# A change to a kernel

A Trainium2 kernel in Tile. Each change is traced through the code before it is run; then its result is given, and at the end why.

## The inputs

From the reference program:

~~~python
D_MODEL = 1024
BATCH = 1
SEQ = 256
DEPTH = 2
HEAD_DIM = 64
ROPE_THETA = 10000.0
GRID_W = 64
Q_BLOCK = 128
EPS = 1e-6
NEG_INF = -1e30
DA_HEADS = 4
GQ_HEADS = 8
GQ_KV = 2
DIL_GROUPS = ((128, 1), (512, 4), (2048, 16))
DIL_HEADS = 8
WIN_BLOCK = 64
NA_HEADS = 8
NA_ROWS = 8
NA_COLS = 16
NA_QC = 16
NA_KC_BLK = NA_QC + NA_COLS
N_BRANCH = 4
BRANCH_W = 512
D_FF = 2816
CONV_W = 3
A_QK = DA_HEADS * 2 * HEAD_DIM
A_V = DA_HEADS * 2 * HEAD_DIM
B_Q = GQ_HEADS * HEAD_DIM
B_KV = GQ_KV * HEAD_DIM
C_QKV = len(DIL_GROUPS) * DIL_HEADS * HEAD_DIM
D_QKV = NA_HEADS * HEAD_DIM
GATE_W = N_BRANCH * D_MODEL
PART_SIZES = (A_QK, A_QK, A_V, B_Q, B_KV, B_KV, C_QKV, C_QKV, C_QKV, D_QKV, D_QKV, D_QKV, GATE_W)
N_IN = sum(PART_SIZES)
kernel_name = 'hybrid_gated_mixer_encoder'
_drawn_inputs = setup_inputs
def setup_inputs(seed: int = 0) -> dict:
    key = jax.random.key(seed)
    ks = jax.random.split(key, 16)
    def nrm(k, shape, scale):
        return jax.random.normal(k, shape, jnp.float32) * scale
    return {
        'x': nrm(ks[0], (BATCH, SEQ, D_MODEL), 1.0),
        'norm1_g': 1.0 + nrm(ks[1], (DEPTH, D_MODEL), 0.02),
        'w_in': nrm(ks[2], (DEPTH, D_MODEL, N_IN), D_MODEL ** -0.5),
        'qk_g': 1.0 + nrm(ks[3], (DEPTH, N_BRANCH, 2, HEAD_DIM), 0.02),
        'lam': nrm(ks[4], (DEPTH, 4, HEAD_DIM), 0.1),
        'subln_g': 1.0 + nrm(ks[5], (DEPTH, 2 * HEAD_DIM), 0.02),
        'rpb': nrm(ks[6], (DEPTH, NA_HEADS, 2 * NA_ROWS - 1, 2 * NA_COLS - 1), 0.1),
        'w_branch': nrm(ks[7], (DEPTH, N_BRANCH, BRANCH_W, D_MODEL), BRANCH_W ** -0.5),
        'w_out': nrm(ks[8], (DEPTH, D_MODEL, D_MODEL), D_MODEL ** -0.5),
        'norm2_g': 1.0 + nrm(ks[9], (DEPTH, D_MODEL), 0.02),
        'w_up': nrm(ks[10], (DEPTH, D_MODEL, 2 * D_FF), D_MODEL ** -0.5),
        'conv_w': nrm(ks[11], (DEPTH, CONV_W, 2 * D_FF), CONV_W ** -0.5),
        'conv_b': nrm(ks[12], (DEPTH, 2 * D_FF), 0.02),
        'w_down': nrm(ks[13], (DEPTH, D_FF, D_MODEL), D_FF ** -0.5),
    }
def setup_inputs(seed=0):
    import zlib
    import numpy as np
    out = dict(_drawn_inputs(seed))
    spreads = {}
    factors = {'qk_g': 3.715, 'subln_g': 4.483, 'rpb': 4.034, 'norm2_g': 2.8, 'conv_b': 2.818}
    for name, (base, spread) in spreads.items():
        noise = np.random.default_rng([zlib.crc32(name.encode()), seed]).standard_normal(out[name].shape)
        drawn = base * np.exp(spread * noise) if base else spread * noise
        out[name] = jnp.asarray(drawn.astype(out[name].dtype))
    for name, factor in factors.items():
        out[name] = (out[name] * factor).astype(out[name].dtype)
    return out
~~~

## The kernel

This version passes the check below.

~~~python
import math
from contextlib import ExitStack
import numpy as np
import concourse.bass as bass
import concourse.tile as tile
from concourse import mybir
from concourse.masks import make_identity
F32 = mybir.dt.float32
F32R = mybir.dt.float32r
AF = mybir.ActivationFunctionType
ALU = mybir.AluOpType
AX = mybir.AxisListType
DM = 1024
S = 256
DEPTH = 2
HD = 64
DFF = 2816
N_IN = 12544
EPS = 1e-6
BIG = 1e30
AQ, AK, AV, BQ, BKV, CQ, CK, CV, DQ, DK, DV, GATES = (
    0, 512, 1024, 1536, 2048, 2304, 3840, 5376, 6912, 7424, 7936, 8448)
MA, MB, MC, MD = range(4)
LOAD_AHEAD = 3
def constants():
    i = np.arange(256)
    tok = 64 * (i % 4) + 4 * (i // 4 % 16) + i // 64
    tile_tok = tok.reshape(2, 128).T
    def angles(pos, dim):
        inv = np.float32(10000.0) ** (-(np.arange(0, dim, 2, dtype=np.float32) / np.float32(dim)))
        return (pos.astype(np.float32)[..., None] * inv.astype(np.float32)).astype(np.float32)
    def half_split(a):
        c, s = np.cos(a), np.sin(a)
        return np.concatenate([c, c], -1), np.concatenate([-s, s], -1)
    rope = np.zeros((128, 2, 2, 2, 64), np.float32)
    rope[:, 0, 0], rope[:, 0, 1] = half_split(angles(tile_tok, 64))
    cr, sr = half_split(angles(tile_tok // 64, 32))
    cc, sc = half_split(angles(tile_tok % 64, 32))
    rope[:, 1, 0] = np.concatenate([cr, cc], -1)
    rope[:, 1, 1] = np.concatenate([sr, sc], -1)
    p = np.arange(128)
    cb = 2 * np.arange(2)[None] + p[:, None] // 64
    c = 16 * cb + p[:, None] // 4 % 4 * 4 + p[:, None] // 16 % 4
    kc = np.clip(16 * cb - 8, 0, 32)[..., None] + np.arange(32)
    start = np.clip(c - 8, 0, 48)[..., None]
    maskd = np.where((kc >= start) & (kc < start + 16), 0.0, BIG).astype(np.float32)
    maskc = np.zeros((128, 2, 384), np.float32)
    cls = p // 4 % 4
    same = np.where(cls[:, None] == cls[None, :64], 0.0, BIG)
    for a in range(2):
        maskc[:, a, :256] = np.where(np.abs(tile_tok[:, a][:, None] - tok[None]) <= 64, 0.0, BIG)
        maskc[:64, a, 320:] = same[:64]
        maskc[64:, a, 256:320] = same[64:]
    perm = np.zeros((128, 128), np.float32)
    perm[64 * (p // 64) + 16 * (3 - p % 4) + 15 - (4 * (p // 4 % 4) + p // 16 % 4), p] = 1.0
    return np.concatenate([rope.reshape(128, -1), maskd.reshape(128, -1), perm], 1), maskc
def half(a, t):
    return a[..., t * 128:(t + 1) * 128]
def four(p):
    return p.rearrange("p (k n) -> p k n", k=4)
class Trunk:
    def __init__(self, tc, ctx, d):
        self.tc, self.nc, self.d = tc, tc.nc, d
        pool = lambda name, bufs, **kw: ctx.enter_context(tc.tile_pool(name=name, bufs=bufs, **kw))
        self.cp = pool("consts", 1)
        self.wp = pool("weights", 5)
        self.ap = pool("acts", 1)
        self.tp = pool("temps", 2)
        self.pp = pool("psum", 1, space=bass.MemoryType.PSUM)
        self.n = 0
        self.pairs = set()
        self.hold = {}
        self.late = set()
        self.jobs = []
        self.sched = {}
    def name(self, s):
        self.n += 1
        return f"{s}_{self.n}"
    def sb(self, pool, tag, shape, dt=F32, bufs=None):
        kw = {} if bufs is None else {"bufs": bufs}
        return pool.tile(shape, dt, tag=tag, name=self.name(tag), **kw)
    def t4(self, shape, dt=F32):
        return self.sb(self.ap, "t4", shape, dt, bufs=14)
    def ps(self, tag, shape=(128, 512)):
        bufs = {"mm": 4, "s": 1, "tp": 2, "o": 1}[tag]
        return self.pp.tile(list(shape), F32, tag=tag, name=self.name(tag), bufs=bufs)
    def small(self, tag, cols, bufs=4):
        return self.sb(self.tp, "sm_" + tag, [128, cols], F32, bufs=bufs)
    def setup(self):
        nc, d = self.nc, self.d
        self.x = self.cp.tile([128, 2, DM], F32, tag="x", name="x")
        self.ident = self.cp.tile([128, 128], F32, tag="ident", name="ident")
        make_identity(nc, self.ident)
        self.mhalf = self.cp.tile([128, 8], F32, tag="mhalf", name="mhalf")
        nc.gpsimd.memset(self.mhalf, -0.5)
        self.cst = self.cp.tile([128, 704], F32, tag="cst", name="cst")
        self.maskc = self.cp.tile([128, 2, 384], F32, tag="maskc", name="maskc")
        self.rope = self.cst[:, :512].rearrange("p (m c t d) -> p m c t d", m=2, c=2, t=2)
        self.maskd = self.cst[:, 512:576].rearrange("p (t k) -> p t k", t=2)
        self.perm = self.cst[:, 576:]
        self.hTh = self.cp.tile([128, 8, S], F32R, tag="hTh", name="hTh")
        self.hTl = self.cp.tile([128, 8, S], F32R, tag="hTl", name="hTl")
        self.tab = self.cp.tile([128, 3, 2, 2, 2, 64], F32, tag="tab", name="tab")
        self.dtab = self.cp.tile([128, 64], F32, tag="dtab", name="dtab")
        self.cwT = self.cp.tile([128, 4, 44], F32, tag="cwT", name="cwT")
    def late_setup(self):
        nc, d = self.nc, self.d
        nc.sync.dma_start(self.cst, d["cst"])
        nc.sync.dma_start(self.maskc, d["maskc"])
    def dram(self, name, offset, ap):
        t = self.d[name]
        return bass.AP(t.tensor, offset, ap)
    def rows(self, name, u, c0, n):
        return self.dram(name, u * DM + c0, [[4 * DM, 16], [64 * DM, 4], [1, n]])
    def load_g(self, l, which):
        g = self.sb(self.cp, "gbc", [128, DM], F32, bufs=1)
        self.nc.sync.dma_start(g, self.dram(which, l * DM, [[0, 128], [1, DM]]))
        return g
    def rsqrt_mean(self, dst, ss, n):
        nc = self.nc
        nc.gpsimd.tensor_scalar(dst, ss, EPS, None, op0=ALU.add)
        nc.gpsimd.tensor_tensor(dst, dst, self.mhalf[:, :n], ALU.pow)
    def prologue(self, l):
        nc = self.nc
        qkg = self.sb(self.cp, "qkg", [128, 4, 2, 64], F32, bufs=1)
        nc.sync.dma_start(qkg, self.dram("qk_g", l * 512, [[0, 128], [1, 512]]))
        lam = self.sb(self.cp, "lam", [128, 4, 64], F32, bufs=1)
        nc.sync.dma_start(lam, self.dram("lam", l * 256, [[0, 128], [1, 256]]))
        self.sg = self.sb(self.cp, "sg", [128, 1], F32, bufs=2)
        nc.sync.dma_start(self.sg, self.dram("subln_g", l * 128, [[1, 128], [1, 1]]))
        self.lambda_init = 0.8 - 0.6 * math.exp(-0.3 * l)
        for m in (MB, MA, MC):
            for k in range(2):
                f = 1.0
                if k == 0:
                    f = -0.125 if m == MC else 0.125
                g = qkg[:, m, k, :]
                for t in range(2):
                    nc.vector.scalar_tensor_tensor(
                        self.tab[:, m, k, 0, t, :], self.rope[:, m % 2, 0, t, :], f, g, op0=ALU.mult, op1=ALU.mult)
                    w = 16 if m == MB else 32
                    v = lambda a: a.rearrange("p (a b w) -> p a b w", b=2, w=w)
                    for b in range(2):
                        nc.vector.scalar_tensor_tensor(
                            v(self.tab[:, m, k, 1, t, :])[:, :, b, :], v(self.rope[:, m % 2, 1, t, :])[:, :, b, :], f,
                            v(g)[:, :, 1 - b, :], op0=ALU.mult, op1=ALU.mult)
        nc.vector.scalar_tensor_tensor(self.dtab, qkg[:, MD, 0, :], -0.125, qkg[:, MD, 1, :], op0=ALU.mult, op1=ALU.mult)
        pr = self.sb(self.tp, "lamp", [128, 2, 64], F32, bufs=1)
        lv = lam.rearrange("p (a b) d -> p a b d", b=2)
        nc.vector.tensor_tensor(pr, lv[:, :, 0, :], lv[:, :, 1, :], ALU.mult)
        s2 = self.small("lam", 2, 2)
        nc.vector.tensor_reduce(s2, pr, AX.X, ALU.add)
        nc.scalar.activation(s2, s2, AF.Exp)
        self.neglam = self.sb(self.cp, "neglam", [128, 1], F32, bufs=2)
        nc.vector.tensor_tensor(self.neglam, s2[:, 1:2], s2[:, 0:1], ALU.subtract)
        nc.vector.tensor_scalar(self.neglam, self.neglam, -self.lambda_init, None, op0=ALU.add)
        nc.vector.tensor_scalar(self.sg, self.sg, 1.0 - self.lambda_init, None, op0=ALU.mult)
    def bias_loads(self, l):
        self.braw = []
        for t in range(2):
            raw = self.t4([128, 8, 125])
            for s in range(2):
                cb = 2 * t + s
                off = l * 3720 + 124 + min(max(16 * cb - 8, 0), 32) - 16 * cb
                for r in range(4):
                    self.nc.sync.dma_start(raw[64 * s + 16 * r:64 * s + 16 * r + 16],
                                           self.dram("rpb", off + 31 * r, [[1, 16], [465, 8], [1, 125]]))
            self.braw.append(raw)
    def neigh_bias(self, slots=None):
        self.G = self.sb(self.ap, "G", [128, 4096], F32, bufs=1)
        self.dbias = self.G[:, :2048].rearrange("p (t h k) -> p t h k", t=2, h=8)
        for i in range(4):
            t, h = i // 2, 4 * (i % 2)
            p = self.ps(("s", "tp", "tp", "o")[i])
            self.nc.tensor.matmul(p[:, :500], self.perm, self.braw[t][:, h:h + 4, :], start=True, stop=True)
            if slots is None:
                self.bias_out(p, t, h)
            else:
                self.at(slots + i, 2, lambda p=p, t=t, h=h: self.bias_out(p, t, h, (self.last_split,)))
    def bias_out(self, p, t, h, after=None):
        base, mb = p[:], self.maskd[:, t, :]
        mk = bass.AP(mb.tensor, mb.offset, [mb.ap[0], (0, 4), (4, 8), (1, 4)])
        for j in range(4):
            rows = bass.AP(base.tensor, base.offset + 125 * j, [base.ap[0], (31, 4), (4, 8), (1, 4)])
            out = self.dbias[:, t, h + j, :].rearrange("p (u c r) -> p r c u", u=4, c=8)
            with self.behind(after):
                self.nc.vector.tensor_tensor(out, mk, rows, ALU.subtract)
    def conv_params(self, l):
        nc = self.nc
        raw = self.t4([44, 4, 128])
        nc.sync.dma_start(raw[:, 0:3, :], self.dram("conv_w", l * 3 * 2 * DFF, [[128, 44], [2 * DFF, 3], [1, 128]]))
        nc.sync.dma_start(raw[:, 3, :], self.dram("conv_b", l * 2 * DFF, [[128, 44], [1, 128]]))
        self.cwraw = raw
    def conv_transpose(self):
        p = self.ps("tp")
        for j in range(4):
            self.nc.tensor.transpose(p[:, j * 44:(j + 1) * 44], self.cwraw[:, j, :], self.ident[:44, :44])
        self.nc.vector.tensor_copy(self.cwT, p[:, :176].rearrange("p (j c) -> p j c", j=4))
    def add_jobs(self, *jobs):
        self.jobs.extend(jobs)
    def load(self, j):
        if j >= len(self.jobs):
            return
        job = self.jobs[j]
        job["w"] = self.sb(self.wp, "w", [128, 2048], F32, bufs=3)
        for dst, src in job["src"](job["w"][:]):
            self.nc.sync.dma_start(dst, src)
    def split(self, i):
        j, c = divmod(i, 2)
        if j >= len(self.jobs):
            return
        job = self.jobs[j]
        hi = self.sb(self.wp, "hi", [128, 1024], F32R, bufs=5)
        lo = self.sb(self.wp, "lo", [128, 1024], F32R, bufs=5)
        w = job["w"][:, c * 1024:(c + 1) * 1024]
        self.nc.scalar.copy(hi, w)
        self.last_split = self.nc.vector.tensor_tensor(lo, w, hi[:].bitcast(F32), ALU.subtract).ins
        job.setdefault("hl", []).append((hi, lo))
    def at(self, j, q, fn):
        self.sched.setdefault((j, q), []).append(fn)
    def fat(self, s, fn):
        j = math.floor(s)
        self.at(j, int((s - j) * 4), fn)
    def run(self):
        for j in range(1, LOAD_AHEAD):
            self.load(j)
        for i in range(3):
            self.split(i)
        for j, job in enumerate(self.jobs):
            first, second = j in self.pairs, j - 1 in self.pairs
            self.load(j + LOAD_AHEAD)
            if not second:
                self.split(2 * j + 3)
            for fn in self.sched.get((j, -1), []):
                fn()
            for q in range(4):
                src, sq = job, q
                if first:
                    src, sq = self.jobs[j + q // 2], q % 2
                elif second:
                    src, sq = self.jobs[j - 1 + q // 2], 2 + q % 2
                src["mm"](src["hl"], sq)
                if q == 1 and j not in self.late:
                    with self.behind(self.hold.get((j, 0))):
                        self.split(2 * j + (3 if second else 4))
                for fn in self.sched.get((j, q), []):
                    fn()
            if second:
                with self.behind(self.hold.get((j, 1))):
                    if j in self.late:
                        self.split(2 * j + 3)
                    self.split(2 * j + 4)
    def behind(self, last):
        stack = ExitStack()
        for i in last or ():
            stack.enter_context(self.tc.issue_after(i))
        return stack
    def mm3(self, out, xh, xl, wh, wl, first, last, stationary_w=False):
        mm = self.nc.tensor.matmul
        if stationary_w:
            mm(out, wh, xh, start=first, stop=False)
            mm(out, wl, xh, start=False, stop=False)
            mm(out, wh, xl, start=False, stop=last)
        else:
            mm(out, xh, wh, start=first, stop=False)
            mm(out, xh, wl, start=False, stop=False)
            mm(out, xl, wh, start=False, stop=last)
    def tok_block(self, src, xs, kt0, nkt, tot, out, cols, tile_major=False, local=False):
        steps = [(k, t) for k in range(nkt) for t in range(2)]
        if tile_major:
            steps = [(k, t) for t in range(2) for k in range(nkt)]
        per = len(steps) // 4
        nh = nkt // 2
        def mm(hl, q):
            xh, xl = xs()
            o = out()
            hv, lv = ([hl[h][i].rearrange("p (k n) -> p k n", k=nh) for h in range(len(hl))] for i in range(2))
            todo = steps[q * per:(q + 1) * per]
            if tile_major and isinstance(o[1], tuple) and q >= 2:
                todo = [(k, 1) for k in range(nkt)]
            for k, t in todo:
                kt = kt0 + k
                kx = k if local else kt
                h, lo = hv[k // nh], lv[k // nh]
                parts = [(o[t], 0, cols)] if not isinstance(o[t], tuple) else [(o[t][i], i * cols // 2, cols // 2) for i in range(2)]
                if tile_major and len(parts) == 2:
                    parts = [parts[q - 2]]
                for p, c0, cn in parts:
                    self.mm3(p[:, :cn], half(xh[:, kx, :], t), half(xl[:, kx, :], t), h[:, k % nh, c0:c0 + cn], lo[:, k % nh, c0:c0 + cn], kt == 0, kt == tot - 1)
        return {"src": src, "mm": mm}
    def wsrc(self, name, base, ld, row0, nkt, col0, cols):
        def src(w):
            return [(w.rearrange("p (k n) -> p k n", k=nkt),
                     self.dram(name, base + row0 * ld + col0, [[ld, 128], [128 * ld, nkt], [1, cols]]))]
        return src
    def in_block(self, l, col0, tile_major=False):
        cell = {}
        def out():
            if "o" not in cell:
                cell["o"] = [self.ps("mm"), self.ps("mm")]
            return cell["o"]
        xs = lambda: (self.hTh, self.hTl)
        for h in range(2):
            self.add_jobs(self.tok_block(self.wsrc("w_in", l * DM * N_IN, N_IN, h * 512, 4, col0, 512),
                                         xs, h * 4, 4, 8, out, 512, tile_major=tile_major))
        return cell
    def norm_vec(self, t, g, ss, n):
        nc = self.nc
        rs = self.small("nr", 1)
        nc.vector.tensor_scalar(rs, ss[:, 0:1], ss[:, 1:2], EPS, op0=ALU.add, op1=ALU.add)
        if n == 3:
            nc.vector.tensor_tensor(rs, rs, ss[:, 2:3], ALU.add)
        nc.gpsimd.tensor_tensor(rs, rs, self.mhalf[:, :1], ALU.pow)
        xn = self.t4([128, DM])
        for i in range(2):
            s = slice(i * 512, (i + 1) * 512)
            nc.vector.scalar_tensor_tensor(xn[:, s], self.x[:, t, s], rs[:, 0:1], g[i] if isinstance(g, list) else g[:, s], op0=ALU.mult, op1=ALU.mult)
        return xn
    def norm_tr(self, t, xn, by_token=False):
        for i in range(2):
            p = self.ps("mm")
            for k in range(4):
                self.nc.tensor.transpose(p[:, k * 128:(k + 1) * 128], xn[:, i * 512 + k * 128:i * 512 + (k + 1) * 128], self.ident)
            hl = [a[:, i * 4:i * 4 + 4, :] for a in (self.hTh, self.hTl)]
            if not by_token:
                last = self.evac_split([(four(p), *(half(a, t) for a in hl))])
                continue
            pv = p.rearrange("p (k u c r) -> p u k c r", k=4, u=2, c=16)
            tv = [a.rearrange("p k (r c u) -> p u k c r", r=4, c=16) for a in hl]
            last = self.evac_split([(pv[:, u], tv[0][:, 2 * t + u], tv[1][:, 2 * t + u]) for u in range(2)])
        return last
    def evac_split(self, parts, scale=None):
        nc = self.nc
        for p, h, lo in parts:
            i0 = nc.scalar.copy(h, p) if scale is None else nc.scalar.activation(h, p, AF.Copy, scale=scale)
        for p, h, lo in parts:
            if scale is None:
                i1 = nc.vector.tensor_tensor(lo, p, h.bitcast(F32), ALU.subtract)
            else:
                i1 = nc.vector.scalar_tensor_tensor(lo, p, scale, h.bitcast(F32), op0=ALU.mult, op1=ALU.subtract)
        return i0.ins, i1.ins
    def sumsq(self, t, cols, ss, i):
        junk = self.sb(self.tp, "sq", [128, 512], F32, bufs=1)
        self.nc.scalar.activation(junk[:, :cols.stop - cols.start], self.x[:, t, cols], AF.Square, scale=1.0 / 32.0,
                                  accum_out=ss[:, i:i + 1])
    def qk_vec(self, p, t, m, k, nh, res):
        nc = self.nc
        w = nh * 64
        sq = self.sb(self.tp, "sq", [128, 512], F32, bufs=1)
        nc.scalar.activation(sq[:, :w], p[:, :w], AF.Square, scale=0.125)
        rs = self.small("qr", 8)
        hv = lambda a: a.rearrange("p (h d) -> p h d", d=64)
        nc.vector.tensor_reduce(rs[:, :nh], hv(sq[:, :w]), AX.X, ALU.add)
        self.rsqrt_mean(rs[:, :nh], rs[:, :nh], nh)
        qn = self.sb(self.tp, "qn", [128, 512], F32, bufs=3)
        nc.vector.tensor_tensor(hv(qn[:, :w]), hv(p[:, :w]), rs[:, :nh].unsqueeze(2).to_broadcast([128, nh, 64]), ALU.mult)
        if m == MD:
            if k == 1:
                nc.vector.tensor_tensor(hv(qn[:, :w]), hv(qn[:, :w]),
                                        self.dtab.unsqueeze(1).to_broadcast([128, nh, 64]), ALU.mult)
        else:
            t2 = self.sb(self.tp, "t2", [128, 512], F32, bufs=1)
            hw = 16 if m == MB else 32
            rv = lambda a: a.rearrange("p (h b w) -> p h b w", b=2, w=hw)
            tv = lambda a: a.rearrange("p (a b w) -> p a b w", b=2, w=hw)
            na = 64 // (2 * hw)
            for a in range(na):
                for b in range(2):
                    o = t2[:, :w].rearrange("p (h a b w) -> p h a b w", a=na, b=2, w=hw)[:, :, a, b, :]
                    i = qn[:, :w].rearrange("p (h a b w) -> p h a b w", a=na, b=2, w=hw)[:, :, a, 1 - b, :]
                    sv = tv(self.tab[:, m, k, 1, t, :])[:, a, b, :]
                    nc.vector.tensor_tensor(o, i, sv.unsqueeze(1).to_broadcast([128, nh, hw]), ALU.mult)
            nc.vector.tensor_tensor(hv(qn[:, :w]), hv(qn[:, :w]),
                                    self.tab[:, m, k, 0, t, :].unsqueeze(1).to_broadcast([128, nh, 64]), ALU.mult)
            nc.vector.tensor_tensor(qn[:, :w], qn[:, :w], t2[:, :w], ALU.add)
        res[t] = qn
    def qk_transpose(self, res, t, dst, m, k):
        nc = self.nc
        qn = res[t]
        p = self.ps("tp")
        if m == MB and k == 1:
            dup = self.sb(self.tp, "t2", [128, 512], F32, bufs=1)
            src = qn[:, :128].rearrange("p (g d) -> p g d", g=2).unsqueeze(2).to_broadcast([128, 2, 2, 64])
            nc.vector.tensor_copy(dup[:, :256].rearrange("p (g r d) -> p g r d", g=2, r=2), src)
            for i in range(2):
                nc.tensor.transpose(p[:, i * 128:(i + 1) * 128], dup[:, i * 128:(i + 1) * 128], self.ident)
            nc.scalar.copy(dst[:, :2, t * 128:(t + 1) * 128], p[:, :256].rearrange("p (k n) -> p k n", k=2))
            return
        for i in range(4):
            nc.tensor.transpose(p[:, i * 128:(i + 1) * 128], qn[:, i * 128:(i + 1) * 128], self.ident)
        if m == MD and k == 0:
            src = p.rearrange("p (k u c j) -> p u k c j", k=4, u=2, c=4)
            out = dst.rearrange("p k (c u j) -> p u k c j", c=4, u=4)
            for u in range(2):
                nc.scalar.copy(out[:, 2 * t + u], src[:, u])
            return
        nc.scalar.copy(dst[:, :, t * 128:(t + 1) * 128], p.rearrange("p (k n) -> p k n", k=4))
    def unit(self, u):
        return {"S": lambda: self.score(u), "T": lambda: self.transp(u), "V": lambda: self.pv(u)}
    def score(self, u):
        nc = self.nc
        m, t = u["m"], u["t"]
        st = u["st"]
        p = self.ps("s")
        e = self.sb(self.tp, "e", [128, 512], F32, bufs=3)
        u["e"] = e
        if "sums" not in st:
            st["sums"] = {}
        if t not in st["sums"]:
            st["sums"][t] = self.small("sums", 8)
        sums = st["sums"][t]
        ts_ = slice(t * 128, (t + 1) * 128)
        if m == MC:
            h = u["h"]
            pr, r = h // 2, slice(64 * (h % 2), 64 * (h % 2) + 64)
            nc.tensor.matmul(p[:, :256], st["qT"][0][r, pr, ts_], st["kT"][0][r, pr, :], start=True, stop=True)
            for b in range(2):
                bs = slice(t * 128 + 64 * b, t * 128 + 64 * b + 64)
                for g in (1, 2):
                    c0 = 256 + 64 * ((g - 1) if b == 0 else (2 - g))
                    nc.tensor.matmul(p[64 * b:64 * b + 64, c0:c0 + 64], st["qT"][g][r, pr, bs], st["kT"][g][r, pr, bs], start=True, stop=True)
            mn = self.small("mn", 4)
            nc.vector.tensor_tensor_reduce(e[:, :384], p[:, :384], self.maskc[:, t, :], 1.0, 3e38, ALU.add, ALU.min, mn[:, 0:1])
            nc.scalar.activation(e[:, :384], e[:, :384], AF.Exp, scale=-1.0, bias=mn[:, 0:1], accum_out=sums[:, h:h + 1])
            return
        if m == MD:
            mn = self.small("mn", 4)
            heads = [2 * i + u["k"] for i in range(4)]
            r = slice(64 * u["k"], 64 * u["k"] + 64)
            for i, h in enumerate(heads):
                kv = st["kT"][0][r, h // 2, :].rearrange("p (u x) -> p u x", u=4)
                for s in range(2):
                    cb = 2 * t + s
                    c0 = min(max(16 * cb - 8, 0), 32)
                    nc.tensor.matmul(p[64 * s:64 * s + 64, i * 128:(i + 1) * 128], st["qT"][0][r, h // 2, 64 * cb:64 * cb + 64],
                                     kv[:, :, c0:c0 + 32], start=True, stop=True)
            for i, h in enumerate(heads):
                s = slice(i * 128, (i + 1) * 128)
                nc.vector.tensor_tensor_reduce(e[:, s], p[:, s], self.dbias[:, t, h, :], 1.0, 3e38, ALU.add, ALU.min, mn[:, i:i + 1])
                nc.scalar.activation(e[:, s], e[:, s], AF.Exp, scale=-1.0, bias=mn[:, i:i + 1], accum_out=sums[:, h:h + 1])
            return
        k = u["k"]
        h0 = 4 * (k // 2) + k % 2
        heads = (h0, h0 + 2)
        r = slice(64 * (h0 % 2), 64 * (h0 % 2) + 64)
        for i, h in enumerate(heads):
            kp = h // 4 if m == MB else h // 2
            nc.tensor.matmul(p[:, i * 256:(i + 1) * 256], st["qT"][0][r, h // 2, ts_], st["kT"][0][r, kp, :], start=True, stop=True)
        mn = self.small("mn", 4)
        nc.vector.tensor_reduce(mn[:, :2], p.rearrange("p (c k) -> p c k", c=2), AX.X, ALU.max, negate=True)
        for i, h in enumerate(heads):
            s = slice(i * 256, (i + 1) * 256)
            nc.scalar.activation(e[:, s], p[:, s], AF.Exp, bias=mn[:, i:i + 1], accum_out=sums[:, h:h + 1])
        if m == MA and k % 2 == 1:
            cf = self.small("cf", 4)
            sv = sums[:, h0 - 1:h0 + 3].rearrange("p (h c) -> p h c", c=2)
            nc.vector.reciprocal(cf[:, 0:2], sv[:, :, 1])
            nc.vector.scalar_tensor_tensor(cf[:, 2:4], sv[:, :, 0], self.neglam_l[u["l"]][:, 0:1], cf[:, 0:2], op0=ALU.mult, op1=ALU.mult)
            e0 = st["prev"]
            for i in range(2):
                s = slice(i * 256, (i + 1) * 256)
                nc.vector.scalar_tensor_tensor(e[:, s], e[:, s], cf[:, 2 + i:3 + i], e0[:, s], op0=ALU.mult, op1=ALU.add)
        st["prev"] = e
    def transp(self, u):
        nc = self.nc
        if u["m"] == MA and u["k"] % 2 == 0:
            return
        n = 3 if u["m"] == MC else 4
        p = self.ps("tp")
        e = u["e"]
        for i in range(n):
            nc.tensor.transpose(p[:, i * 128:(i + 1) * 128], e[:, i * 128:(i + 1) * 128], self.ident)
        pt = self.sb(self.tp, "pt", [128, 512], F32, bufs=2)
        nc.vector.tensor_copy(pt[:, :n * 128], p[:, :n * 128])
        u["pt"] = pt
    def pv(self, u):
        nc = self.nc
        if u["m"] == MA and u["k"] % 2 == 0:
            return
        m, t, st, pt = u["m"], u["t"], u["st"], u["pt"]
        o = st.setdefault("o", {})
        if t not in o:
            o[t] = self.ps("o")
        o = o[t]
        v = st["v"]
        blk = lambda i: pt[:, i * 128:(i + 1) * 128]
        if m == MC:
            h = u["h"]
            s = slice(h * 64, (h + 1) * 64)
            for i in range(2):
                nc.tensor.matmul(o[:, s], blk(i), v[0][:, i, s], start=i == 0, stop=False)
            for b in range(2):
                nc.tensor.matmul(o[64 * b:64 * b + 64, s], blk(2)[:, 64 * b:64 * b + 64], v[1 + b][:, t, s], start=False, stop=True)
        elif m == MD:
            for i in range(4):
                h = 2 * i + u["k"]
                hs = slice(h * 64, (h + 1) * 64)
                for s in range(2):
                    nc.tensor.matmul(o[64 * s:64 * s + 64, hs], blk(i)[:, 64 * s:64 * s + 64], v[1 + t][:, s, hs], start=True, stop=True)
        elif m == MA:
            for c in range(2):
                h = u["k"] - 1 + c
                s = slice(h * 128, (h + 1) * 128)
                for i in range(2):
                    nc.tensor.matmul(o[:, s], blk(2 * c + i), v[0][:, i, s], start=i == 0, stop=i == 1)
        else:
            for c in range(2):
                h = 4 * (u["k"] // 2) + u["k"] % 2 + 2 * c
                s = slice(h * 64, (h + 1) * 64)
                vs = slice((h // 4) * 64, (h // 4) * 64 + 64) if m == MB else s
                for i in range(2):
                    nc.tensor.matmul(o[:, s], blk(2 * c + i), v[0][:, i, vs], start=i == 0, stop=i == 1)
        if u["last"]:
            self.finish(u, o)
    def finish(self, u, o):
        nc = self.nc
        m, t, st = u["m"], u["t"], u["st"]
        sums = st["sums"][t]
        nh = 4 if m == MA else 8
        d = 512 // nh
        hv = lambda a: a.rearrange("p (h d) -> p h d", d=d)
        if "osb" not in st:
            st["osb"] = self.t4([128, 2, 512])
        osb = st["osb"]
        r = self.small("rcp", 8)
        if m == MA:
            nc.vector.reciprocal(r[:, :4], sums.rearrange("p (h c) -> p h c", c=2)[:, :, 0])
            sq = self.sb(self.tp, "sq", [128, 512], F32, bufs=1)
            nc.vector.tensor_tensor(hv(osb[:, t, :]), hv(o[:]), r[:, :4].unsqueeze(2).to_broadcast([128, 4, 128]), ALU.mult)
            nc.scalar.activation(sq, osb[:, t, :], AF.Square, scale=1.0 / math.sqrt(128.0))
            rr = self.small("rr", 4)
            nc.vector.tensor_reduce(rr, hv(sq[:]), AX.X, ALU.add)
            self.rsqrt_mean(rr[:, :4], rr[:, :4], 4)
            nc.vector.tensor_tensor(hv(osb[:, t, :]), hv(osb[:, t, :]), rr.unsqueeze(2).to_broadcast([128, 4, 128]), ALU.mult)
        else:
            nc.vector.reciprocal(r, sums)
            nc.vector.tensor_tensor(hv(osb[:, t, :]), hv(o[:]), r.unsqueeze(2).to_broadcast([128, 8, 64]), ALU.mult)
    def o_transpose(self, st, m, t):
        nc = self.nc
        if "oTh" not in st:
            st["oTh"] = self.t4([128, 4, S], F32R)
            st["oTl"] = self.t4([128, 4, S], F32R)
        p = self.ps("tp")
        for i in range(4):
            nc.tensor.transpose(p[:, i * 128:(i + 1) * 128], st["osb"][:, t, i * 128:(i + 1) * 128], self.ident)
        oh, ol = st["oTh"][:], st["oTl"][:]
        if m == MD:
            pv = p.rearrange("p (k s u j) -> p s k u j", k=4, s=2, u=4)
            v = lambda a: a.rearrange("p k (u t s j) -> p t s k u j", u=4, t=2, s=2)[:, t]
            self.evac_split([(pv[:, s], v(oh)[:, s], v(ol)[:, s]) for s in range(2)])
        else:
            self.evac_split([(four(p), half(oh, t), half(ol, t))], scale=st["scale"][:, 0:1] if m == MA else None)
    def layer(self, l):
        nc = self.nc
        base = len(self.jobs)
        J = lambda s: base + s
        if not hasattr(self, "neglam_l"):
            self.neglam_l, self.sg_l = {}, {}
        def start():
            if l == 0:
                self.late_setup()
                self.bias_loads(0)
            self.prologue(l)
            if l == 0:
                self.neigh_bias()
            self.neglam_l[l] = self.neglam
            self.sg_l[l] = self.sg
        stt = [{"qT": [], "kT": [], "v": []} for _ in range(4)]
        slot = [0]
        def qk(m, k, col0, tile_major=False):
            cell = self.in_block(l, col0, tile_major)
            slot[0] += 2
            e = slot[0] - 1
            res = {}
            c2 = {}
            def vec(t):
                self.qk_vec(cell["o"][t], t, m, k, 8, res)
            def tr(t):
                if "d" not in c2:
                    c2["d"] = self.t4([128, 4, S])
                    stt[m]["kT" if k else "qT"].append(c2["d"])
                self.qk_transpose(res, t, c2["d"], m, k)
            self.at(J(e), 3, lambda: vec(0))
            self.at(J(e), 3, lambda: vec(1))
            self.at(J(e + 2), 0, lambda: tr(0))
            self.at(J(e + 2), 2, lambda: tr(1))
        def vblock(m, col0, g=0):
            cell = self.in_block(l, col0)
            slot[0] += 2
            e = slot[0] - 1
            def ev():
                v = stt[m]["v"]
                if g == 0:
                    v.append(self.t4([128, 2, 512]))
                elif g == 1:
                    v.extend([self.t4([128, 2, 512]), self.t4([128, 2, 512])])
                for t in range(2):
                    o = cell["o"][t]
                    if g == 0:
                        nc.scalar.copy(v[0][:, t, :], o)
                        continue
                    for b in range(2):
                        r = slice(64 * b, 64 * b + 64)
                        w = r if g == 1 else slice(64 - 64 * b, 128 - 64 * b)
                        nc.scalar.copy(v[1 + b][w, t, :], o[r])
            def windows():
                v = stt[MD]["v"]
                for i in range(2):
                    v.append(self.t4([128, 2, 512]))
                for cb in range(4):
                    c0 = min(max(16 * cb - 8, 0), 32)
                    for u in range(4):
                        nc.sync.dma_start(v[1 + cb // 2][32 * u:32 * u + 32, cb % 2, :],
                                          v[0][64 * (u % 2) + c0:64 * (u % 2) + c0 + 32, u // 2, :])
            self.at(J(e), 3, ev)
            if m == MD:
                self.at(J(e + 1), 1, windows)
        def bkv():
            cell = {}
            def out():
                if "o" not in cell:
                    cell["o"] = [self.ps("mm"), self.ps("mm")]
                return cell["o"]
            self.add_jobs(self.tok_block(self.wsrc("w_in", l * DM * N_IN, N_IN, 0, 8, BKV, 256),
                                         lambda: (self.hTh, self.hTl), 0, 8, 8, out, 256))
            slot[0] += 1
            e = slot[0] - 1
            res, c2 = {}, {}
            def vec():
                v = self.t4([128, 2, 128])
                stt[MB]["v"].append(v)
                for t in range(2):
                    self.qk_vec(cell["o"][t], t, MB, 1, 2, res)
                    nc.scalar.copy(v[:, t, :], cell["o"][t][:, 128:256])
            def tr(t):
                if "d" not in c2:
                    c2["d"] = self.t4([128, 2, S])
                    stt[MB]["kT"].append(c2["d"])
                self.qk_transpose(res, t, c2["d"], MB, 1)
            self.at(J(e), 3, vec)
            self.at(J(e + 2), 0, lambda: tr(0))
            self.at(J(e + 2), 2, lambda: tr(1))
        def gate(i, c, first):
            cell = self.in_block(l, GATES + i * DM + c * 512)
            slot[0] += 2
            e = slot[0] - 1
            def ev():
                if first and c == 0:
                    self.G = self.sb(self.ap, "G", [128, 4096], F32, bufs=1)
                for t in range(2):
                    nc.scalar.activation(self.gslice(c, t), cell["o"][t], AF.Tanh, scale=0.5)
            self.at(J(e), 3, ev)
        def branch(i, c, first):
            cell = {}
            def out():
                if "o" not in cell:
                    cell["o"] = [self.ps("mm"), self.ps("mm")]
                return cell["o"]
            xs = lambda: (stt[i]["oTh"], stt[i]["oTl"])
            self.add_jobs(self.tok_block(self.wsrc("w_branch", (l * 4 + i) * 512 * DM, DM, 0, 4, c * 512, 512),
                                         xs, 0, 4, 4, out, 512))
            slot[0] += 1
            e = slot[0] - 1
            def ev():
                for t in range(2):
                    g, mg = self.gslice(c, t), self.mslice(c, t)
                    if first:
                        nc.vector.scalar_tensor_tensor(mg, g, 1.0, cell["o"][t], op0=ALU.add, op1=ALU.mult)
                    else:
                        nc.vector.scalar_tensor_tensor(g, g, 1.0, cell["o"][t], op0=ALU.add, op1=ALU.mult)
                        nc.vector.tensor_tensor(mg, mg, g, ALU.add)
            self.at(J(e), 3, ev)
        def units(m, s0, step=1):
            n = {MA: 4, MB: 4, MC: 8, MD: 2}[m]
            i = 0
            for t in range(2):
                for k in range(n):
                    u = {"m": m, "t": t, "st": stt[m], "l": l, "last": k == n - 1, ("h" if m == MC else "k"): k}
                    s = s0 + i * step
                    self.fat(J(s), lambda u=u: self.score(u))
                    self.fat(J(s + 1.25), lambda u=u: self.transp(u))
                    self.fat(J(s + 2), lambda u=u: self.pv(u))
                    i += 1
        def scale_a():
            stt[MA]["scale"] = self.sg_l[l]
        self.pairs.add(J(0))
        qk(MD, 0, DQ, tile_major=True)
        qk(MD, 1, DK)
        vblock(MD, DV)
        qk(MB, 0, BQ)
        bkv()
        qk(MA, 0, AQ)
        qk(MA, 1, AK)
        vblock(MA, AV)
        for g in range(3):
            qk(MC, 0, CQ + g * 512)
            qk(MC, 1, CK + g * 512)
        for g in range(3):
            vblock(MC, CV + g * 512, g)
        if l + 1 < DEPTH:
            self.at(J(54), -1, lambda: self.bias_loads(l + 1))
        self.at(J(0), -1, start)
        self.at(J(20), -1, scale_a)
        units(MD, 6)
        units(MB, 14)
        units(MA, 22)
        units(MC, 31, 0.9)
        for n, i in enumerate((MD, MB, MA, MC)):
            if i != MC:
                for c in range(2):
                    gate(i, c, n == 0)
                for t in range(2):
                    self.at(J(slot[0] - 2), t, lambda i=i, t=t: self.o_transpose(stt[i], i, t))
                for c in range(2):
                    branch(i, c, n == 0)
            else:
                for c in range(2):
                    gate(i, c, n == 0)
                    if c == 0:
                        for t in range(2):
                            self.at(J(slot[0] - 1), t, lambda i=i, t=t: self.o_transpose(stt[i], i, t))
                    branch(i, c, n == 0)
        ns = slot[0]
        mt = {}
        def merged_t(i, t):
            if i not in mt:
                mt[i] = (self.t4([128, 4, S], F32R), self.t4([128, 4, S], F32R))
            p = self.ps("tp")
            for k in range(4):
                nc.tensor.transpose(p[:, k * 128:(k + 1) * 128], self.mslice(i, t)[:, k * 128:(k + 1) * 128], self.ident)
            self.evac_split([(four(p), half(mt[i][0][:], t), half(mt[i][1][:], t))], scale=0.5)
        for t in range(2):
            self.at(J(ns - 3), 1 + t, lambda t=t: merged_t(0, t))
            self.at(J(ns), t, lambda t=t: merged_t(1, t))
        acc = {}
        def wout_out(c):
            def out():
                if c not in acc:
                    acc[c] = [self.ps("mm"), self.ps("mm")]
                    if c == 1:
                        acc[c][1] = (acc[c][1], self.ps("o"))
                return acc[c]
            return out
        for kh in range(2):
            for c in range(2):
                self.add_jobs(self.tok_block(self.wsrc("w_out", l * DM * DM, DM, kh * 512, 4, c * 512, 512),
                                             lambda kh=kh: mt[kh], kh * 4, 4, 8, wout_out(c), 512,
                                             tile_major=(kh == 1), local=True))
        sst = {}
        def resid(t, cols, src, i):
            if t not in sst:
                sst[t] = self.small("ss", 4)
            xs = self.x[:, t, cols]
            nc.vector.tensor_tensor(xs, xs, src, ALU.add)
            self.sumsq(t, cols, sst[t], i)
        def out_c0(t):
            resid(t, slice(0, 512), acc[0][t], 0)
        def pre_norm2():
            self.g2 = self.load_g(l, "norm2_g")
            self.conv_params(l)
        def out_c1(t, h):
            if t == 0 and h == 1:
                resid(0, slice(512, 1024), acc[1][0], 1)
            elif t == 1:
                resid(1, slice(512 + h * 256, 768 + h * 256), acc[1][1][h][:, :256], 1 + h)
            if h == 1:
                last = self.norm_tr(t, self.norm_vec(t, self.g2, sst[t], 2 + t), by_token=True)
                self.hold[J(ns + 3), t] = last
                if t == 1:
                    if l + 1 < DEPTH:
                        self.neigh_bias(J(ns + 5))
        self.at(J(40), -1, pre_norm2)
        self.at(J(ns + 1), 3, self.conv_transpose)
        self.pairs.add(J(ns + 2))
        self.late.add(J(ns + 3))
        self.at(J(ns + 2), 1, lambda: out_c0(0))
        self.at(J(ns + 2), 3, lambda: out_c1(0, 1))
        self.at(J(ns + 3), 1, lambda: out_c0(1))
        self.at(J(ns + 3), 2, lambda: out_c1(1, 0))
        self.at(J(ns + 3), 3, lambda: out_c1(1, 1))
        slot[0] += 4
        gh = {}
        def up(c):
            cell = {}
            def src(w):
                wv = w.rearrange("p (z k n) -> p z k n", z=2, k=8)
                b0 = l * DM * 2 * DFF
                return [(wv[:, z], self.dram("w_up", b0 + z * DFF + c * 128, [[2 * DFF, 128], [128 * 2 * DFF, 8], [1, 128]]))
                        for z in range(2)]
            def mm(hl, q):
                if "o" not in cell:
                    cell["o"] = self.ps("mm")
                o = cell["o"]
                z = q // 2
                hv, lv = (a.rearrange("p (k n) -> p k n", k=8) for a in hl[z])
                for k in range(4 * (q % 2), 4 * (q % 2) + 4):
                    self.mm3(o[:, z * 256:(z + 1) * 256], self.hTh[:, k, :], self.hTl[:, k, :], hv[:, k, :], lv[:, k, :],
                             k == 0, k == 7, stationary_w=True)
            def post():
                o = cell["o"]
                y = self.sb(self.tp, "e", [128, 512], F32, bufs=3)
                cw = lambda j, z: self.cwT[:, j, z * 22 + c:z * 22 + c + 1]
                for z in range(2):
                    b = z * 256
                    nc.scalar.activation(y[:, b:b + 256], o[:, b:b + 256], AF.Identity, scale=cw(1, z), bias=cw(3, z))
                    nc.vector.scalar_tensor_tensor(y[:, b + 1:b + 256], o[:, b:b + 255], cw(0, z), y[:, b + 1:b + 256],
                                                   op0=ALU.mult, op1=ALU.add)
                    nc.vector.scalar_tensor_tensor(y[:, b:b + 255], o[:, b + 1:b + 256], cw(2, z), y[:, b:b + 255],
                                                   op0=ALU.mult, op1=ALU.add)
                s = self.sb(self.tp, "pt", [128, 512], F32, bufs=2)
                nc.scalar.activation(s[:, :256], y[:, :256], AF.Silu)
                nc.vector.tensor_tensor(s[:, 256:], s[:, :256], y[:, 256:], ALU.mult)
                if c % 4 == 0:
                    gh[c // 4] = (self.t4([128, 4, S], F32R), self.t4([128, 4, S], F32R))
                h, lo = (a[:, c % 4, :].rearrange("p (u c r) -> p r c u", u=4, c=16) for a in gh[c // 4])
                g = s[:, 256:].rearrange("p (r c u) -> p r c u", r=4, c=16)
                nc.scalar.copy(h, g)
                nc.vector.tensor_tensor(lo, g, h.bitcast(F32), ALU.subtract)
            self.add_jobs({"src": src, "mm": mm})
            slot[0] += 1
            self.at(J(slot[0] - 1), 3, post)
        for c in range(22):
            up(c)
        dacc = []
        def down(i):
            def mm(hl, q):
                if not dacc:
                    dacc.extend([self.ps("s"), self.ps("tp"), self.ps("tp"), self.ps("o")])
                steps = [(k, t) for k in range(2) for t in range(2)]
                pairs = [(steps[q][0], steps[q][1], c) for c in range(2)]
                if i == 9:
                    pairs = [(q % 2, q // 2, c) for c in range(2)]
                if i == 10:
                    pairs = [(k, q // 2, q % 2) for k in range(2)]
                for k, t, c in pairs:
                    kt = 2 * i + k
                    g, gl = gh[kt // 4]
                    sl = slice(t * 128, (t + 1) * 128)
                    cs = slice(c * 512, (c + 1) * 512)
                    self.mm3(dacc[2 * t + c][:, :], g[:, kt % 4, sl], gl[:, kt % 4, sl], hl[k][0][:, cs], hl[k][1][:, cs], kt == 0, kt == 21)
            self.add_jobs({"src": self.wsrc("w_down", l * DFF * DM, DM, i * 256, 2, 0, 1024), "mm": mm})
            slot[0] += 1
        for i in range(11):
            down(i)
        e = slot[0] - 1
        sst2 = {}
        def fin(t, c):
            cs = slice(c * 512, (c + 1) * 512)
            xs = self.x[:, t, cs]
            nc.vector.tensor_tensor(xs, xs, dacc[2 * t + c], ALU.add)
            if l + 1 == DEPTH:
                for u in (2 * t, 2 * t + 1):
                    (nc.sync, nc.scalar)[u % 2].dma_start(self.rows("out", u, c * 512, 512), self.x[64 * (u % 2):64 * (u % 2) + 64, t, cs])
                return
            if c == 0:
                sst2[t] = self.small("ss", 4)
            self.sumsq(t, cs, sst2[t], c)
            if c == 1:
                xn = self.norm_vec(t, self.g1, sst2[t], 2)
                if t == 0:
                    self.hold[J(e), 0] = self.norm_tr(0, xn)
                else:
                    self.at(J(e + 1), 0, lambda: self.norm_tr(1, xn))
        if l + 1 < DEPTH:
            def lg():
                self.g1 = self.load_g(l + 1, "norm1_g")
            self.at(J(e - 12), -1, lg)
        self.pairs.add(J(e - 1))
        for t in range(2):
            for c in range(2):
                self.at(J(e - 1 + t), 2 + c, lambda t=t, c=c: fin(t, c))
    def gslice(self, c, t):
        o = 2048 + c * 1024 + t * 512
        return self.G[:, o:o + 512]
    def mslice(self, c, t):
        o = c * 1024 + t * 512
        return self.G[:, o:o + 512]
    def first_norm(self):
        nc, d = self.nc, self.d
        warm = self.small("warm", 1, 1)
        nc.scalar.activation(warm, self.mhalf[:, :1], AF.Exp)
        job = self.jobs[0]
        job["w"] = self.sb(self.wp, "w", [128, 2048], F32, bufs=3)
        (dst, src), = job["src"](job["w"][:])
        for t in range(2):
            for u in (2 * t, 2 * t + 1):
                nc.sync.dma_start(self.x[64 * (u % 2):64 * (u % 2) + 64, t, :], self.rows("x", u, 0, DM))
            nc.sync.dma_start(dst[:, 2 * t:2 * t + 2], bass.AP(src.tensor, src.offset + t * 256 * N_IN, [src.ap[0], (src.ap[1][0], 2), src.ap[2]]))
            if t == 0:
                row = self.t4([1, DM])
                nc.scalar.dma_start(row, self.dram("norm1_g", 0, [[DM, 1], [1, DM]]))
        ones = self.small("ones", 128, 1)[:1]
        nc.gpsimd.memset(ones, 1.0)
        g = [self.ps("mm") for i in range(2)]
        for i in range(2):
            nc.tensor.matmul(g[i], ones, row[:, i * 512:(i + 1) * 512], start=True, stop=True)
        for t in range(2):
            ss = self.small("ss", 4)
            for i in range(2):
                self.sumsq(t, slice(i * 512, (i + 1) * 512), ss, i)
            xn = self.norm_vec(t, g, ss, 2)
            if t == 0:
                self.norm_tr(0, xn)
            else:
                self.at(0, 0, lambda: self.norm_tr(1, xn))
def trunk_kernel(tc, d):
    with ExitStack() as ctx:
        k = Trunk(tc, ctx, d)
        for l in range(DEPTH):
            k.layer(l)
        k.setup()
        k.first_norm()
        k.run()
_INS = ["x", "norm1_g", "w_in", "qk_g", "lam", "subln_g", "rpb", "w_branch", "w_out", "norm2_g", "w_up", "conv_w", "conv_b", "w_down"]
def build(shapes):
    import concourse.bacc as _bacc
    nc = _bacc.Bacc("TRN2", target_bir_lowering=False, num_devices=1)
    d = {n: nc.dram_tensor(f"in_{n}_dram", s, mybir.dt.float32, kind="ExternalInput").ap() for n, s in shapes.items()}
    d["out"] = nc.dram_tensor("out_0_dram", (1, S, DM), mybir.dt.float32, kind="ExternalOutput").ap()
    with tile.TileContext(nc, schedule_with_timeline_sim=True) as tc:
        trunk_kernel(tc, d)
    return nc
def kernel(**inputs):
    from concourse.bass_utils import run_bass_kernel_spmd as _run
    arrays = {n: np.ascontiguousarray(inputs[n]) for n in _INS}
    arrays["cst"], arrays["maskc"] = constants()
    nc = build({n: a.shape for n, a in arrays.items()})
    r = _run(nc, [{f"in_{n}_dram": a for n, a in arrays.items()}], core_ids=[0])
    return r.results[0]["out_0_dram"]
~~~

## The check

Each version is built for the chip and then run in the instruction-level simulator with its race detector on. The run must end, and the outputs must be finite and agree with the reference within bounds. A version can fail by a data race, a semaphore race, a deadlock, NaN or inf, wrong values, a read of memory that it has not written, or a refusal by the build. The simulator fills memory that was never written with NaN and refuses most reads of bytes that still belong to an earlier tile. Tile gives a tile its slot at its first write; tiles of one tag take their slots in the order in which the code first writes them, while other ready work may be reordered; a deadlock over slots is found when the kernel is built.

## Change 1, to the kernel above

~~~diff
--- before.py
+++ after.py
@@ -683,6 +683,21 @@
                     i += 1
         def scale_a():
             stt[MA]["scale"] = self.sg_l[l]
+        def mix(i, first=False):
+            if i != MC:
+                for c in range(2):
+                    gate(i, c, first)
+                for t in range(2):
+                    self.at(J(slot[0] - 2), t, lambda i=i, t=t: self.o_transpose(stt[i], i, t))
+                for c in range(2):
+                    branch(i, c, first)
+                return
+            for c in range(2):
+                gate(i, c, first)
+                if c == 0:
+                    for t in range(2):
+                        self.at(J(slot[0] - 1), t, lambda i=i, t=t: self.o_transpose(stt[i], i, t))
+                branch(i, c, first)
         self.pairs.add(J(0))
         qk(MD, 0, DQ, tile_major=True)
         qk(MD, 1, DK)
@@ -692,34 +707,23 @@
         qk(MA, 0, AQ)
         qk(MA, 1, AK)
         vblock(MA, AV)
+        mix(MD, True)
         for g in range(3):
             qk(MC, 0, CQ + g * 512)
             qk(MC, 1, CK + g * 512)
         for g in range(3):
             vblock(MC, CV + g * 512, g)
+        mix(MB)
+        mix(MA)
+        mix(MC)
         if l + 1 < DEPTH:
             self.at(J(54), -1, lambda: self.bias_loads(l + 1))
         self.at(J(0), -1, start)
         self.at(J(20), -1, scale_a)
         units(MD, 6)
-        units(MB, 14)
-        units(MA, 22)
-        units(MC, 31, 0.9)
-        for n, i in enumerate((MD, MB, MA, MC)):
-            if i != MC:
-                for c in range(2):
-                    gate(i, c, n == 0)
-                for t in range(2):
-                    self.at(J(slot[0] - 2), t, lambda i=i, t=t: self.o_transpose(stt[i], i, t))
-                for c in range(2):
-                    branch(i, c, n == 0)
-            else:
-                for c in range(2):
-                    gate(i, c, n == 0)
-                    if c == 0:
-                        for t in range(2):
-                            self.at(J(slot[0] - 1), t, lambda i=i, t=t: self.o_transpose(stt[i], i, t))
-                    branch(i, c, n == 0)
+        units(MB, 10)
+        units(MA, 18, 1.25)
+        units(MC, 37, 0.85)
         ns = slot[0]
         mt = {}
         def merged_t(i, t):
~~~

### Trace

1. The diff in order.
   - Hunk 1 adds `mix(i, first)`. It wraps the old gate / `o_transpose` / branch loop body and touches tag `G`, the `t4` tag, PSUM tags `mm` and `tp`, and `slot[0]`.
   - Hunk 2a calls `mix(MD, True)` after `vblock(MA, AV)`, ahead of the MC projections. The other three `mix` calls follow the MC `vblock`s.
   - Hunk 2b moves `units(MB, 14)` to 10, `units(MA, 22)` to 18 with step 1.25, and `units(MC, 31, 0.9)` to 37 with step 0.85. This moves accesses to PSUM tags `s`, `tp`, `o` and to temps `e`, `pt`.
   - Hunk 2c removes the old loop.

2. Job numbers, with `base` 0 for layer 0.
   - MD q takes jobs 0,1; MD k 2,3; MD v 4,5; MB q 6,7; `bkv` 8; MA q 9,10; MA k 11,12; MA v 13,14.
   - `mix(MD)` takes gates 15-18 and branches 19,20.
   - MC q/k take 21-32 and MC v 33-38.
   - MB mix takes 39-44, MA mix 45-50 and MC mix 51-56.
   - `ns` is 57, as before: old MC mix also ended at 56. The fixed numbers `J(54)`, `J(40)` and `J(20)` therefore still refer to the same distance from the tail.

3. Is `G` replaced while `dbias` is still read? `dbias` is `self.G[:, :2048]`, read by MD scores at 6, 7, 8 and 9. The new `G` comes from `ev` of the first MD gate, with e = 16, at (16,3). Seven jobs separate them, and the old tile's last reader precedes the first write of the new one. Branch MD then writes `mslice` at 19 and 20, before any `mg, mg, g` add from MB at 43. Gate MB overwrites `gslice` at (40,3) and (42,3), after branch MD has used it. The accumulation order MD, MB, MA, MC is unchanged.

4. Is the MD output ready for its earlier `o_transpose`? At that call `slot[0]` is 19, so it runs at (17,0) and (17,1). The last MD `pv` is unit 3: s = 9, V at 11, q 0, where `finish` writes `osb[:, 1]`. The branch jobs 19,20 then read `oTh`/`oTl`. The order holds.

5. MB operands against the new start at 10.
   - MB q has e = 7, so its transposes are at (9,0) and (9,2). Both halves of `qT` exist by job 10.
   - `bkv` has `slot[0] += 1; e = slot[0] - 1`, giving e = 8. Its `vec` runs at (8,3).
   - Its key transposes are `self.at(J(e + 2), 0, lambda: tr(0))` and `self.at(J(e + 2), 2, lambda: tr(1))`, which are (10,0) and (10,2).
   - Unit 0 of MB has s = 10 + 0 and goes through `self.fat(J(s), ...)` to (10,0).

6. What happens at (10,0)? `at` appends, and `bkv()` registered before `units(MB, 10)`, so `tr(0)` runs first and then `score(u)`. Does `score` read only the first half of the keys? For MB it issues `nc.tensor.matmul(p[:, i * 256:(i + 1) * 256], st["qT"][0][r, h // 2, ts_], st["kT"][0][r, kp, :], ...)`. The query is sliced by `ts_`, but the key operand is `[r, kp, :]`, all 256 columns.

7. Who has written columns 128:256 of that key tile? `c2["d"] = self.t4([128, 2, S])` is made at `tr(0)`. The only writer is `qk_transpose`, whose MB k = 1 arm ends in `nc.scalar.copy(dst[:, :2, t * 128:(t + 1) * 128], ...)`. With t = 0 this fills columns 0:128. Columns 128:256 are filled by `tr(1)`, traced at q = 2 of job 10. In `run`, q 0's functions run before q 1 and q 2, so the score's read comes ahead of the write in program order.

8. Could scheduling mend this? Dependencies follow the traced order: the later `tr(1)` copy is a write after the score's read of those bytes, so it is made to follow that read. Reordering other ready work cannot put the copy first. The old start at 14 left four jobs between the two. The fault is on the direct path of layer 0 and recurs in layer 1 with the same offsets.

9. What do those bytes hold? Counting `t4` first writes up to there:
   - `row`, two `xn` and two `braw` make 5.
   - MD `qT`, `kT`, `v0` and two windows make 10.
   - The `bkv` value tile is 11, MB `qT` 12, MD `osb` 13 (at (9,0), from unit 1) and MB `kT` 14.

   The tag has 14 slots, so the slot is either untouched (NaN fill) or recycled from a released tile such as `row` or `braw`. In both cases unit 0's matmul takes key columns that this tile does not yet hold.

10. MA at 18, step 1.25: MA k has e = 12, so its transposes are at (14,0) and (14,2); v is at (14,3). `scale_a` at 20 precedes the MA `o_transpose` at 47. The last MA V is 26.75 + 2 = 28.75. The `o` bank changes hands cleanly: MB's last V is 19 and MA's first real V is 21.25.

11. MC at 37: the last k has e = 32, so `tr(1)` is at (34,2). v group 2 has e = 38, so it is written at (38,3), and the first V is at 39. The last unit is 37 + 15·0.85 = 49.75, V at 51.75, before the MC `o_transpose` at 52. These orders hold.

12. Do the 14 `t4` slots deadlock? At job 41 the live tiles are MB and MA `osb` (2), six MC q/k, three MC v, and `cwraw` from job 40, which makes 12; MB `oTh`/`oTl` make 14. MB `osb` then drops out. MC `osb` arrives at 44.95, making 14 with MB's `oT` pair. At 47 the MA pair brings it to 14 again after MB's pair is released. It is tight, yet each new tile finds a slot whose release depends only on earlier code, so no cycle forms.

13. Weighing. The relocated gates, `G`, the MA and MC schedules and the slot counts all trace clean. The MB start at 10 does not: its first `score` reads all 256 key columns when only the first 128 have been written, with the writer of the rest two quarter-steps later in the program. This is certain on every schedule. The expected first failure is a read of unwritten or stale bytes in `kT`; NaN downstream would only be its consequence.

Verdict before the run: it reads memory that it has not written, or goes out of bounds (chance of passing: 3 in 100).

### Result

The version read memory that it had not written, or went out of bounds.

~~~text
RuntimeError: Attempt to read data for sbuf tensor t4_171_932 (id: 150) accessed memory that's partially uninitialized
~~~

## Trying a fix

Steps 5 to 7 found this fault. The partially uninitialized `t4` tensor is MB's `kT`: `units(MB, 10)` puts `score` after `tr(0)` but before `tr(1)`, at quarter 2. A repair has to start MB units after that copy, keeping the early schedule.

~~~diff
--- before.py
+++ after.py
@@ -722,5 +722,5 @@
         self.at(J(20), -1, scale_a)
         units(MD, 6)
-        units(MB, 10)
+        units(MB, 11)
         units(MA, 18, 1.25)
         units(MC, 37, 0.85)
~~~

The first MB `score` moves to (11,0), after `tr(1)` at (10,2). MB's last score is at 18 and its last V at 20, before MA's first real V at 21.25, so the single `o` bank still passes in order. At 18 three `e` tiles are live, exactly its buffer count, and one is released at 18.25. `osb` of MB first appears at 16; the `t4` peak stays 14, at 41 and 47. A slot deadlock hidden so far is the remaining, small risk. Chance of passing: 90 in 100.

The patched version passed the check.

The run confirms that the patched version passes in the simulator; it was not run on a chip. The patch cures the fault: the key tile is whole before the first MB score. It gives up one of the four jobs by which change 1 advanced MB, and keeps the rest. The try spoke of a slot deadlock "hidden so far", but such a deadlock is found when the kernel is built, and change 1 had been built before its read was refused; only one made by the new start was still possible. Moving `bkv`'s `tr(1)` to quarter 0 of job 10, still registered before `units`, is another place to mend; no run tested it.

## Why change 1 failed

The deciding rule comes from the check: a matmul's read, as here, of memory that the program has not written is refused. Program order fixes which bytes are written by then, because a copy traced after a read of its bytes is made to wait for that read.

Before the change, the same `score` and transposes were protected by `units(MB, 14)`, which started four jobs after the job that completes the keys.

A chip would be harmed too (not run): by the code, MB's unit 0 of each layer, heads 0 and 2 of the first token tile, would score half its keys from whatever bytes lay there.

The trace in hindsight. Steps 6 and 7 decided it, and step 8 holds too: the traced order keeps the later copy behind the read. Step 5's slot arithmetic, e = 8 for `bkv`, recounts correctly.

Step 9 left open whether the slot was fresh or recycled; the message settles that the checker saw bytes as uninitialised, and "partially" fits the half written by `tr(0)`. The slot itself stays unidentified.

Steps 3, 10 and 11, on `G`, MA and MC, recount correctly for the failing version. In the patched version MB's last V moves from 19 to 20, still ahead of MA's first real V. That version passed with the relocated mix and the MA and MC starts in place.

To carry over. When the start of a consumer is moved earlier in a hand-numbered schedule, compare its slot with the slot of the last piece of every operand tile, and check whether the read is sliced as the writes are or spans the whole tile.
